# A change to a kernel

A Trainium2 kernel in Tile. Each change is traced through the code before it is run; then its result is given, and at the end why.

## The inputs

From the reference program:

~~~python
D_MODEL = 2048
BATCH = 1
SEQ = 256
DEPTH = 2
N_MIXERS = 2
N_ATTN_LAYERS = (DEPTH + N_MIXERS - 1) // N_MIXERS
N_RNN_LAYERS = DEPTH // N_MIXERS
GRID_W = 64
ROPE_THETA = 10000.0
HEAD_DIM = 128
N_Q_HEADS = D_MODEL // HEAD_DIM
N_KV_HEADS = 4
GQA_GROUP = N_Q_HEADS // N_KV_HEADS
Q_BLOCK = 128
ROPE_AXIS_DIM = HEAD_DIM // 2
ROPE_FREQS = ROPE_AXIS_DIM // 2
QKV_DIM = (N_Q_HEADS + 2 * N_KV_HEADS) * HEAD_DIM
D_RNN = D_MODEL
RNN_BLOCK_W = 256
RNN_BLOCKS = D_RNN // RNN_BLOCK_W
CONV_W = 4
CONV_LEFT = 2
CONV_RIGHT = CONV_W - 1 - CONV_LEFT
LRU_C = 8.0
D_FF = -(-8 * D_MODEL // (3 * 256)) * 256
EPS = 1e-6
kernel_name = "hybrid_axial_gqa_rglru_encoder"
_drawn_inputs = setup_inputs
def setup_inputs(seed: int = 0) -> dict:
    key = jax.random.key(seed)
    ks = jax.random.split(key, 24)
    f32 = jnp.float32
    def nrm(k, shape, fan_in):
        return jax.random.normal(k, shape, f32) * (fan_in ** -0.5)
    def small(k, shape, scale=0.01):
        return jax.random.normal(k, shape, f32) * scale
    u = jax.random.uniform(ks[15], (N_RNN_LAYERS, 2, D_RNN), f32, minval=0.9, maxval=0.999)
    s_lam = u ** (1.0 / LRU_C)
    rnn_lambda = jnp.log(s_lam) - jnp.log1p(-s_lam)
    return {
        "x": jax.random.normal(ks[0], (BATCH, SEQ, D_MODEL), f32),
        "norm_mix": 1.0 + small(ks[1], (DEPTH, D_MODEL), 0.02),
        "norm_ffn": 1.0 + small(ks[2], (DEPTH, D_MODEL), 0.02),
        "attn_w_qkv": nrm(ks[3], (N_ATTN_LAYERS, D_MODEL, QKV_DIM), D_MODEL),
        "attn_q_gain": 1.0 + small(ks[4], (N_ATTN_LAYERS, HEAD_DIM), 0.02),
        "attn_k_gain": 1.0 + small(ks[5], (N_ATTN_LAYERS, HEAD_DIM), 0.02),
        "attn_w_o": nrm(ks[6], (N_ATTN_LAYERS, N_Q_HEADS * HEAD_DIM, D_MODEL), N_Q_HEADS * HEAD_DIM),
        "rnn_w_in": nrm(ks[7], (N_RNN_LAYERS, D_MODEL, 2 * D_RNN), D_MODEL),
        "rnn_conv_w": nrm(ks[8], (N_RNN_LAYERS, CONV_W, D_RNN), CONV_W),
        "rnn_conv_b": small(ks[9], (N_RNN_LAYERS, D_RNN)),
        "rnn_w_a": nrm(ks[10], (N_RNN_LAYERS, 2, RNN_BLOCKS, RNN_BLOCK_W, RNN_BLOCK_W), RNN_BLOCK_W),
        "rnn_b_a": small(ks[11], (N_RNN_LAYERS, 2, D_RNN)),
        "rnn_w_i": nrm(ks[12], (N_RNN_LAYERS, 2, RNN_BLOCKS, RNN_BLOCK_W, RNN_BLOCK_W), RNN_BLOCK_W),
        "rnn_b_i": small(ks[13], (N_RNN_LAYERS, 2, D_RNN)),
        "rnn_lambda": rnn_lambda,
        "rnn_w_out": nrm(ks[14], (N_RNN_LAYERS, D_RNN, D_MODEL), D_RNN),
        "ffn_w_gate": nrm(ks[16], (DEPTH, D_MODEL, D_FF), D_MODEL),
        "ffn_w_up": nrm(ks[17], (DEPTH, D_MODEL, D_FF), D_MODEL),
        "ffn_w_down": nrm(ks[18], (DEPTH, D_FF, D_MODEL), D_FF),
    }
def setup_inputs(seed=0):
    import zlib
    import numpy as np
    out = dict(_drawn_inputs(seed))
    spreads = {}
    factors = {'norm_mix': 3.765,
     'norm_ffn': 2.669,
     'attn_q_gain': 8.0,
     'attn_k_gain': 8.0,
     'rnn_b_a': 44.938,
     'rnn_b_i': 32.626,
     'rnn_conv_b': 3.228}
    for name, (base, spread) in spreads.items():
        noise = np.random.default_rng([zlib.crc32(name.encode()), seed]).standard_normal(out[name].shape)
        drawn = base * np.exp(spread * noise) if base else spread * noise
        out[name] = __import__('jax').numpy.asarray(drawn.astype(out[name].dtype))
    for name, factor in factors.items():
        out[name] = (out[name] * factor).astype(out[name].dtype)
    return out
~~~

## The kernel

This version passes the check below.

~~~python
from contextlib import ExitStack
from functools import partial
import numpy as np
import concourse.bacc as bacc
import concourse.bass as bass
import concourse.tile as tile
from concourse import mybir
from concourse._compat import with_exitstack
from concourse.bass_utils import run_bass_kernel_spmd
F32 = mybir.dt.float32
F32R = mybir.dt.float32r
AF = mybir.ActivationFunctionType
ALU = mybir.AluOpType
AX = mybir.AxisListType
P = 128
S = 256
D = 2048
KT = D // P
NQ = 16
NKV = 4
GROUP = NQ // NKV
NBLK = 8
DFF = 5632
PARTS = [8, 8, 8, 8, 12]
UNIT = 4
SEVEN = (0, 3, 5)
FEWER = (0, 5)
FEW = (1, 2)
HALF = 8
CHUNK = HALF * P
WIDE = 512
RING = 5
MORE = 2
NW = D // WIDE
COMMON = {"nsq", "ssq", "nm", "nr", "rsq_s"}
EPS = 1e-6
LRU_C = 8.0
GRID_W = 64
WARM = 11
FIRST = 41
ONES = 2
NORM = 9
SPREAD = 26
ROTATE = (6, 10, 14, 18)
KEYS = (46, 49, 52, 55)
VALUE = 30
USUAL = (17, 22, 17, 8, 9)
EARLY = (32, 31, 30, 28, 26, 24)
LATE = ((10, 23, 15, 13, 9), (5, 18, 17, 9, 5))
GATE_BUFS = 4
WHEN = (18, 25, 32, 39, 42, 46, 50, 54, 58, 60, 62, 64, 66, 70, 74)
WHEN_FIRST = (28, 34, 40, 46, 49, 53, 57, 60, 62, 64, 66, 68, 70, 74, 78)
WHEN_LAST = (5, 9, 13, 17, 19, 20, 21, 24, 24, 25, 26, 27, 33, 39, 39)
PK = {}
_o = 0
for _n, _w in (
    ("norm_mix", 32), ("gains", 2), ("norm_ffn", 32), ("conv_w", 64), ("conv_b", 16),
    ("b_a", 32), ("b_i", 32), ("lam", 32),
):
    PK[_n] = _o
    _o += _w
PKW = _o
PK0 = 34
AXES = [64 * a + 32 * h + f for h in range(2) for a in range(2) for f in range(32)]
@with_exitstack
def trunk(ctx, tc, w, out):
    nc = tc.nc
    act, dve, pool, pe, sync = nc.scalar, nc.vector, nc.gpsimd, nc.tensor, nc.sync
    cst = ctx.enter_context(tc.tile_pool(name="cst", bufs=1))
    wp = ctx.enter_context(tc.tile_pool(name="wp", bufs=3))
    xp = ctx.enter_context(tc.tile_pool(name="xp", bufs=16))
    tp = ctx.enter_context(tc.tile_pool(name="tp", bufs=2))
    scope = [tp]
    ps_a = ctx.enter_context(tc.tile_pool(name="ps_a", bufs=4, space=bass.MemoryType.PSUM))
    ps_m = ctx.enter_context(tc.tile_pool(name="ps_m", bufs=4, space=bass.MemoryType.PSUM))
    uid = [0]
    def nm(s):
        uid[0] += 1
        return f"{s}_{uid[0]}"
    def tmp(tag, shape=(P, S), dt=F32, bufs=2):
        pl = tp if tag in COMMON else scope[-1]
        return pl.tile(list(shape), dt, tag=tag, name=nm(tag), bufs=bufs)
    newest = {}
    def follow(i, j):
        tc.add_manual_dep(
            i.ins, j.ins.name,
            mybir.DependencyInfo(mybir.DependencyClass.NoSync, mybir.DependencyReason.DATA),
            reason="order",
        )
    ring, held, ft = [0], [], []
    def parts(shape):
        n = ring[0] = (ring[0] + 1) % (RING + MORE)
        if ft and n >= RING:
            return [scope[-1].tile(shape, F32R, tag="x" + t, name=nm(t), bufs=MORE) for t in ("hi", "lo")]
        return [wp.tile(shape, F32R, tag=t, name=nm(t), bufs=RING) for t in ("hi", "lo")]
    def behind(key, i):
        if key in newest:
            follow(i, newest[key])
        newest[key] = i
    def load_half(src, pieces=1, then=None):
        raw = wp.tile([P, CHUNK], F32, tag="raw", name=nm("raw"), bufs=RING)
        hi, lo = parts([P, CHUNK])
        newest["load"] = sync.dma_start(out=raw.rearrange("p (a b) -> p a b", a=src.shape[1]), in_=src)
        for i in range(pieces):
            sl = slice(i * CHUNK // pieces, (i + 1) * CHUNK // pieces)
            if i == pieces - 1 and then:
                then()
            behind("cast", act.copy(hi[:, sl], raw[:, sl]))
            behind("rest", dve.tensor_tensor(lo[:, sl], raw[:, sl], hi[:, sl].bitcast(F32), ALU.subtract))
        for rule in held:
            rule[0] -= 1
            if rule[0] < 0:
                follow(newest[rule[1]], rule[2])
        return hi, lo
    def load_seven(srcs):
        raw = [wp.tile([P, 2, WIDE], F32, tag="raw", name=nm("raw"), bufs=RING) for _ in range(2)]
        for r, src in zip(raw, srcs):
            sync.dma_start(out=r, in_=src)
        (b11, b21), (b12, b22) = ([r[:, j, :] for j in range(2)] for r in raw)
        got = {}
        def two(src, names):
            hi, lo = parts([P, 2, WIDE]) if len(names) > 1 else [tmp(t, (P, 1, WIDE), F32R) for t in ("ohi", "olo")]
            behind("cast", act.copy(hi, src))
            for j, name in enumerate(names):
                got[name] = hi[:, j, :], lo[:, j, :]
            return lambda: behind("rest", dve.tensor_tensor(lo, src, hi[:].bitcast(F32), ALU.subtract))
        def add(o, x, y):
            behind("rest", dve.tensor_tensor(o, x, y, ALU.add))
        sums = [tmp("ws", (P, 2, WIDE)) for _ in range(2)]
        (t1, t3), (t2, t4) = ([t[:, j, :] for j in range(2)] for t in sums)
        two(raw[0], ("b11", "b21"))()
        add(t1, b11, b12)
        add(t3, b12, b22)
        two(raw[1][:, 1:, :], ("b22",))()
        first = two(sums[0], ("t1", "t3"))
        add(t2, t1, b22)
        add(t4, t2, b21)
        second = two(sums[1], ("t2", "t4"))
        first()
        second()
        return got
    def halves(src):
        return [src[:, a : a + HALF, :] for a in range(0, KT, HALF)]
    def pairs(src):
        return [src[c] for c in range(src.shape[0])]
    def out_order(src, late=1):
        groups = [pairs(src[g]) for g in range(NW)]
        return sum([g[:-late] for g in groups[:2]] + [g[-late:] for g in groups[:2]] + groups[2:], [])
    def ffn_plan():
        at = np.cumsum([0] + PARTS) // UNIT
        plan = [("unit", i) for i in range(at[1])]
        for p in range(len(PARTS) - 1):
            for n, i in enumerate(range(at[p + 1], at[p + 2])):
                plan.append(("unit", i))
                plan += [("down", (p, g)) for g in range(2 * n, min(2 * n + 2, NW))]
        return plan
    def ffn_order(l):
        seq = []
        for what, i in ffn_plan():
            if what == "down":
                seq += pairs(w[f"w_down{l}_{i[0]}"][i[1]])
                continue
            both = [(w[f"w_gate{l}"][i, c], w[f"w_up{l}"][i, c]) for c in range(KT // 2)]
            seq += sum(([b] if c in (FEWER if i in FEW else SEVEN) else list(b) for c, b in enumerate(both)), [])
        return seq + out_order(w[f"w_down{l}_{len(PARTS) - 1}"], UNIT // 2)
    order = [w["w_k"][i] for i in range(2 * KT // 4)]
    order += sum((halves(w["w_qv"][h % 20]) for h in range(NQ, NQ + 20)), [])
    order += out_order(w["w_o"]) + ffn_order(0)
    for b in range(-1, NBLK):
        xin = range(2 * b + 2, 2 * b + 4) if b + 1 < NBLK else []
        yin = range(KT + 2 * b, KT + 2 * b + 2) if b >= 0 else []
        both = [halves(w["w_in"][c]) for c in (*xin, *yin)]
        order += sum(zip(*both), ()) if b < 0 else sum(both, [])
    order += out_order(w["w_out"]) + ffn_order(1)
    taken = [0]
    def half():
        n = taken[0]
        taken[0] += 1
        if n == 0:
            return load_half(order[n], 2, partial(load_x, 0, 4))
        if n < KT // 2 and n % 2 == 0:
            load_x(2 * n, 4)
        if n == KT // 2 - 2:
            load_tables()
        got = (load_seven if isinstance(order[n], tuple) else load_half)(order[n])
        if n == KT // 2 + 1:
            follow(sync.dma_start(out=x_tm, in_=w["xt"]), newest["load"])
        g = n - KT // 2 - 2
        if 0 < g <= NW:
            follow(newest["cast"], newest["square"])
        if 0 <= g < NW:
            token_squares(g)
        return got
    def narrow():
        hi, lo = half()
        return [(hi[:, i * P : (i + 1) * P], lo[:, i * P : (i + 1) * P]) for i in range(HALF)]
    clock = [0]
    waiting = []
    def later(delay, fn):
        waiting.append((clock[0] + delay, fn))
    def step():
        clock[0] += 1
        due = [i for i, (t, _) in enumerate(waiting) if t <= clock[0]]
        if due:
            waiting.pop(due[0])[1]()
    def flush():
        while waiting:
            waiting.pop(0)[1]()
    def new_acc():
        return ps_a.tile([P, 2 * S], F32, tag="acc", name=nm("acc"))
    TURNED = ((0, 0), (0, 1), (1, 1), (1, 0))
    def blocks(acc, wt, xs, k0, total=KT):
        for i in range(0, len(wt), 2):
            last = k0 + i + 2 == total
            for n, (j, part) in enumerate(TURNED):
                k, w, stop = k0 + i + j, wt[i + j][part], last and n == 3
                if part:
                    pe.matmul(acc[:, S:], w, xs[k][:, :S], start=False, stop=stop)
                else:
                    pe.matmul(acc, w, xs[k], start=(k == 0), stop=stop)
                if n % 2:
                    step()
    def project(xs):
        acc = new_acc()
        for k0 in range(0, len(xs), HALF):
            blocks(acc, narrow(), xs, k0, len(xs))
        return acc
    def three(o, hi, lo, x, start, stop):
        pe.matmul(o, hi, x[:, :S], start=start, stop=False)
        pe.matmul(o, hi, x[:, S:], start=False, stop=False)
        pe.matmul(o, lo, x[:, :S], start=False, stop=stop)
    def project_sums(xs, n):
        banks = [new_acc() for _ in range(n)]
        for k0 in range(0, KT, HALF):
            wts = [narrow() for _ in banks]
            for i in range(0, HALF, HALF // n):
                for bank, wt in zip(banks, wts):
                    for k in range(k0 + i, k0 + i + HALF // n):
                        three(bank[:, :S], *wt[k - k0], xs[k], k == 0, k == KT - 1)
                        step()
        return [(bank[:, :S], bank[:, S:]) for bank in banks]
    def block(xs, k, a):
        return tuple(xs[k][:, s + a * P : s + (a + 1) * P] for s in (0, S))
    def product(o, x, wt, start, stop):
        (xh, xl), (wh, wl) = x, wt
        pe.matmul(o, xh, wh, start=start, stop=False)
        pe.matmul(o, xl, wh, start=False, stop=False)
        step()
        pe.matmul(o, xh, wl, start=False, stop=stop)
        step()
    def wide(accs, xs, k0, total, fresh=None):
        hi, lo = half()
        fresh = fresh or (k0 == 0, k0 == 0)
        for j in range(CHUNK // WIDE):
            k = k0 + j
            wh, wl = (t[:, j * WIDE : (j + 1) * WIDE] for t in (hi, lo))
            for a in range(2):
                product(accs[a], block(xs, k, a), (wh, wl), j == 0 and fresh[a], k == total - 1)
    def wide_project(xs, total, bank=new_acc):
        accs = [bank() for _ in range(2)]
        for k0 in range(0, total, 2):
            wide(accs, xs, k0, total)
        return accs
    def add_residual(g, accs, norm, store=False):
        for a in range(2):
            o = x_tm[:, a, g * WIDE : (g + 1) * WIDE]
            dve.tensor_tensor(o, o, accs[a], ALU.add)
            if store:
                sync.dma_start(out=out[:, a, g * WIDE : (g + 1) * WIDE], in_=o)
        if norm is not None:
            norm.add(g)
    def groups(xs, total, ready, between, done):
        front = [[new_acc() for _ in range(2)] for _ in range(2)]
        for accs in front:
            for k0 in range(0, ready, 2):
                wide(accs, xs, k0, total)
        between()
        for g in range(NW):
            for k0 in range(ready, total, 2) if g < 2 else ():
                wide(front[g], xs, k0, total)
            done(g, front[g] if g < 2 else wide_project(xs, total))
    def output(xs, norm, close):
        def between():
            flush()
            close()
        groups(xs, KT, KT - 2, between, partial(add_residual, norm=norm))
    def evac(acc, tag):
        t = tmp(tag, bufs=4)
        act.copy(t, acc[:, S:])
        dve.tensor_tensor(t, acc[:, :S], t, ALU.add)
        return t
    def split(dst, src):
        dve.tensor_copy(dst[:, :S], src)
        dve.tensor_tensor(dst[:, S:], src, dst[:, :S].bitcast(F32), ALU.subtract)
    x_tm = cst.tile([P, 2, D], F32, tag="x", name="x")
    ident = cst.tile([P, P], F32, tag="ident", name="ident")
    pk = cst.tile([P, PKW], F32, tag="pk", name="pk")
    at = ctx.enter_context(ExitStack())
    ap = at.enter_context(tc.tile_pool(name="ap", bufs=2))
    scope.append(ap)
    xq = [ap.tile([P, 4, S], F32, tag=f"xq{k}", name=f"xq{k}", bufs=1) for k in range(KT // 4)]
    cn = ap.tile([P, 2 * S], F32, tag="cn", name="cn", bufs=1)
    ones = cst.tile([P, P], F32, tag="ones", name="ones")
    act.dma_start(out=pk[:, :PK0], in_=w["pk"][:, :PK0])
    pool.memset(ones, 1.0)
    idle = ps_m.tile([P, P], F32, tag="pm", name=nm("pm"))
    for i in range(WARM):
        pe.matmul(idle, ones, ones, start=True, stop=True)
    rope_c, rope_s = cn[:, :S], cn[:, S:]
    def col(name, i):
        o = PK[name] + i
        return pk[:, o : o + 1]
    def turn_blocks(src, engines, own=None):
        turned = tmp("turned", (P, 2, WIDE), bufs=1)
        own = tmp("hid", (P, 2, WIDE), bufs=1) if own is None else own
        dve.transpose(turned, src)
        t = own.rearrange("p a (b c) -> p (a b) c", c=S)
        for i in range(4):
            of = turned[32 * i : 32 * i + 32].rearrange("p a (k j c) -> p k a j c", k=4, j=4)
            for j in range(4):
                to = t[32 * j : 32 * j + 32].rearrange("p k (a i c) -> p k a i c", a=2, i=4)
                eng = engines[(4 * i + j) % len(engines)]
                (eng.copy if eng is act else eng.tensor_copy)(to[:, :, :, i, :], of[:, :, :, j, :])
        return t
    class Norm:
        def __init__(self, gname, gofs):
            self.g = (gname, gofs)
            self.xs = []
            self.ss = tmp("ssq", (P, 2, NW))
            self.forms = {}
        def scale(self, src):
            k = len(self.xs)
            g = col(self.g[0], self.g[1] + k)
            t = xp.tile([P, 2 * S], F32R, tag="xg", name=nm("xg"), bufs=16)
            newest["xh"] = act.activation(t[:, :S], src, AF.Copy, scale=g)
            newest["xl"] = dve.scalar_tensor_tensor(
                t[:, S:], src, g, t[:, :S].bitcast(F32), ALU.mult, ALU.subtract
            )
            self.xs.append(t)
        def square(self, g, a):
            sq = tmp("nsq", (P, WIDE), bufs=1)
            o = x_tm[:, a, g * WIDE : (g + 1) * WIDE]
            return act.activation(sq, o, AF.Square, accum_out=self.ss[:, a, g : g + 1])
        def add(self, g):
            for a in range(2):
                self.square(g, a)
            if g == NW - 1:
                self.finish()
            self.turn(g, (act, pool) if g < NW - 1 else (dve, act, dve, pool))
            if g == NW - 1 and self.g[0] == "norm_mix":
                held.extend([[4, "cast", newest["xh"]], [4, "rest", newest["xl"]]])
        def turn(self, g, engines):
            t = turn_blocks(x_tm[:, :, g * WIDE : (g + 1) * WIDE], engines)
            for k in range(4):
                self.scale(t[:, k, :])
            for i in range(2):
                if self.g[0] == "norm_ffn" and 2 * g + i in SEVEN:
                    self.form(2 * g + i, t[:, 2 * i : 2 * i + 2, :])
        def form(self, c, src):
            v, t = (tmp(f"e{i}", (P, 2 * S), bufs=1).rearrange("p (a b) -> p a b", a=n) for i, n in ((0, 2), (1, 4)))
            for j in range(2):
                act.activation(v[:, j, :], src[:, j, :], AF.Copy, scale=col(self.g[0], self.g[1] + 2 * c + j))
            (a11, a21), (a12, a22) = ([v[:, j, a * P : (a + 1) * P] for a in range(2)] for j in range(2))
            for i, x, y, op in (
                (0, a21, a22, ALU.subtract), (1, a11, a21, ALU.subtract),
                (2, t[:, 0, :], a11, ALU.subtract), (3, a12, t[:, 2, :], ALU.add),
            ):
                pool.tensor_tensor(t[:, i, :], x, y, op)
            hi, lo = (tmp(f"f{n}", (P, 4, P), F32R, bufs=len(SEVEN)) for n in "hl")
            act.copy(hi, t)
            dve.tensor_tensor(lo, t, hi[:].bitcast(F32), ALU.subtract)
            self.forms[c] = [(hi[:, i, :], lo[:, i, :]) for i in range(4)]
        def mean(self):
            ms = tmp("nm", (P, 2))
            dve.tensor_reduce(ms, self.ss, AX.X, ALU.add)
            return ms
        def finish(self):
            ms = self.mean()
            dve.tensor_scalar(ms, ms, 1.0 / D, EPS, ALU.mult, ALU.add)
            self.r = rsqrt(ms, "nr")
        def spread(self):
            dg, pst = tmp("dg", bufs=1), ps_m.tile([P, 2 * S], F32, tag="pm", name=nm("pm"))
            for a in range(2):
                sl = slice(a * P, a * P + P)
                dve.tensor_scalar(dg[:, sl], ident, self.r[:, a : a + 1], None, ALU.mult)
                pe.matmul(pst[:, sl], ones, dg[:, sl], start=True, stop=True)
            self.row = tmp("row", bufs=1)
            act.copy(self.row, pst[:, :S])
    def rsqrt(v, tag):
        shape = v.shape
        r = tmp(tag, shape)
        t = tmp("rsq_t" if shape[1] == S else "rsq_s", shape)
        table_act(t, v, AF.Ln)
        table_act(r, t, AF.Exp, scale=-0.5)
        dve.tensor_tensor(t, v, r, ALU.mult)
        dve.scalar_tensor_tensor(t, t, -0.5, r, ALU.mult, ALU.mult)
        dve.scalar_tensor_tensor(r, t, 1.5, r, ALU.add, ALU.mult)
        return r
    prev = [None]
    def table_op(i):
        if prev[0] is not None:
            follow(i, prev[0])
        prev[0] = i
    def table_act(*a, **k):
        table_op(act.activation(*a, **k))
    def ln_exp_tables():
        table_op(act.preload_act_table_set("natural_log_exp_and_others"))
    ln_exp_tables()
    n0 = Norm("norm_mix", 0)
    def load_x(k0, n):
        a = k0 % 4
        sync.dma_start(out=xq[k0 // 4][:, a : a + n, :], in_=w["x"][:, k0 : k0 + n, :])
        for k in range(n):
            n0.scale(xq[k0 // 4][:, a + k, :])
    eb = ap.tile([P, S], F32, tag="eb", name="eb", bufs=1)
    ebt = ap.tile([P, 2], F32, tag="ebt", name="ebt", bufs=1)
    gq = ap.tile([P, 1], F32, tag="gq", name="gq", bufs=1)
    rope = []
    r_t = []
    def token_squares(g):
        for a in range(2):
            newest["square"] = n0.square(g, a)
            follow(newest["square"], newest["cast"])
    def load_tables():
        sync.dma_start(out=cn, in_=w["cn"][:, : 2 * S])
        sync.dma_start(out=ident, in_=w["cn"][:, 2 * S :])
        dve.tensor_scalar(gq, col("gains", 0), float(P) ** -0.5, None, ALU.mult)
        tabs = [ap.tile([P, S], F32, tag=f"rope{k}", name=f"rope{k}", bufs=1) for k in range(2)]
        for t, src in zip(tabs, (rope_c, rope_s)):
            act.activation(t, src, AF.Copy, scale=gq)
        for src in (rope_c, rope_s):
            act.activation(src, src, AF.Copy, scale=col("gains", 1))
        rope.extend([tabs, (rope_c, rope_s)])
    def first_rms():
        ms = n0.mean()
        dve.tensor_scalar(ebt, ms, EPS / D, EPS * EPS, ALU.mult, ALU.add)
        dg = eb
        for a in range(2):
            dve.tensor_scalar(dg[:, a * P : (a + 1) * P], ident, ebt[:, a : a + 1], None, ALU.mult)
        dve.tensor_scalar(ms, ms, 1.0 / D, EPS, ALU.mult, ALU.add)
        r_t.append(rsqrt(ms, "rt0"))
        keys_values()
        def over_tokens():
            pst = ps_m.tile([P, 2 * S], F32, tag="pm", name=nm("pm"))
            for a in range(2):
                sl = slice(a * P, a * P + P)
                pe.matmul(pst[:, sl], ones, dg[:, sl], start=True, stop=True)
            act.copy(eb, pst[:, :S])
        later(ONES, over_tokens)
    k_acc = [new_acc() for _ in range(NKV)]
    for i in range(2 * KT // 4):
        wt = narrow()
        for j in range(2):
            blocks(k_acc[2 * (i % 2) + j], wt[4 * j : 4 * j + 4], n0.xs, 4 * (i // 2))
    later(FIRST, first_rms)
    def rope_sum(y, tabs, dst, eng=pool):
        c, s = tabs
        b = tmp("hb")
        for i in range(2):
            j = 1 - i
            eng.tensor_tensor(b[64 * j : 64 * j + 64], y[64 * i : 64 * i + 64], s[64 * i : 64 * i + 64], ALU.mult)
        eng.tensor_tensor(dst, y, c, ALU.mult)
        eng.tensor_tensor(dst, dst, b, ALU.add)
    def key(h, acc):
        y = evac(acc, "hy")
        sq = tmp("hsq" if h < 2 else "hq")
        pair = tmp("pr", (P, 2, S)) if h % 2 == 0 else None
        kf.extend([pair[:, i, :] for i in range(2)] if pair is not None else [])
        def rotate():
            act.activation(sq, y, AF.Square)
            rope_sum(y, rope[1], kf[h], dve)
        def stage():
            pst = ps_m.tile([P, 2 * S], F32, tag="pm", name=nm("pm"))
            pe.matmul(pst[:, :S], ones, sq, start=True, stop=True)
            v = tmp("fg")
            dve.scalar_tensor_tensor(v, pst[:, :S], 1.0 / P, eb, ALU.mult, ALU.add)
            dve.tensor_tensor(kf[h], kf[h], rsqrt(v, "fu"), ALU.mult)
            split(kT[h], kf[h])
        later(ROTATE[h], rotate)
        later(KEYS[h], stage)
    kf = []
    kT, vt = [], []
    def keys_values():
        kv = [ap.tile([P, 2, 2 * S], F32R, tag=f"xq{k}", name=f"kv{k}", bufs=1) for k in range(KT // 4)]
        kT.extend(kv[h // 2][:, h % 2, :] for h in range(NKV))
        vt.extend(kv[2 + h // 2][:, h % 2, :].rearrange("p (a b d) -> p a b d", a=2, b=2) for h in range(NKV))
    for h in range(NKV):
        key(h, k_acc[h])
    def value(h, acc):
        t = evac(acc, "hy")
        def stage():
            pst = ps_m.tile([P, 2 * S], F32, tag="pm", name=nm("pm"))
            for a in range(2):
                pe.transpose(pst[:, a * P : (a + 1) * P], t[:, a * P : (a + 1) * P], ident)
            for a in range(2):
                src, r = pst[:, a * P : (a + 1) * P], r_t[0][:, a : a + 1]
                act.activation(vt[h][:, 0, a, :], src, AF.Copy, scale=r)
                dve.scalar_tensor_tensor(vt[h][:, 1, a, :], src, r, vt[h][:, 0, a, :].bitcast(F32), ALU.mult, ALU.subtract)
        later(VALUE, stage)
    for h in range(NKV):
        value(h, project(n0.xs))
    sync.dma_start(out=pk[:, PK0:], in_=w["pk"][:, PK0:])
    def attend(h, acc, dst):
        late = h >= NQ - 1
        eng = dve if late else pool
        d_sum, d_sc, d_turn, d_val, d_split = LATE[h - NQ] if h >= NQ - 2 else USUAL
        if h < len(EARLY):
            d_sc = EARLY[h]
        g = h // GROUP
        y = evac(acc, "hy")
        q = tmp("hq")
        rope_sum(y, rope[0], q, eng)
        qs = tmp("qs", (P, 2 * S), F32R)
        ms = tmp("ms", (P, 2))
        def sums():
            yt = ps_m.tile([P, 2, P], F32, tag="pm", name=nm("pm"))
            for a in range(2):
                pe.transpose(yt[:, a, :], y[:, a * P : (a + 1) * P], ident)
            for a in range(2):
                act.activation(yt[:, a, :], yt[:, a, :], AF.Square, accum_out=ms[:, a : a + 1])
        def scores():
            sc = ps_m.tile([P, 2, S], F32, tag="pm", name=nm("pm"))
            for a in range(2):
                three(sc[:, a, :], qs[:, a * P : (a + 1) * P], qs[:, S + a * P : S + (a + 1) * P], kT[g], True, True)
            v = tmp("hv2", (P, 2))
            dve.scalar_tensor_tensor(v, ms, 1.0 / P, ebt, ALU.mult, ALU.add)
            f = rsqrt(v, "hf2")
            mx = tmp("mx", (P, 2))
            dve.tensor_reduce(mx, sc, AX.X, ALU.max, negate=True)
            dve.tensor_tensor(mx, mx, f, ALU.mult)
            pr = tmp("pr", (P, 2, S))
            sm = tmp("sm", (P, 2))
            for a in range(2):
                o = slice(a, a + 1)
                table_act(pr[:, a, :], sc[:, a, :], AF.Exp, bias=mx[:, o], scale=f[:, o], accum_out=sm[:, o])
            rs = tmp("rs", (P, 2))
            dve.reciprocal(rs, sm)
            for a in range(2):
                dve.tensor_scalar(pr[:, a, :], pr[:, a, :], rs[:, a : a + 1], None, ALU.mult)
            def turn():
                pt = ps_m.tile([P, 2, S], F32, tag="pm", name=nm("pm"))
                for b in range(2):
                    for a in range(2):
                        pe.transpose(pt[:, b, a * P : (a + 1) * P], pr[:, a, b * P : (b + 1) * P], ident)
                pT = tmp("pT", (P, 2, 2 * S), F32R)
                act.copy(pT[:, :, :S], pt)
                dve.tensor_tensor(pT[:, :, S:], pt, pT[:, :, :S].bitcast(F32), ALU.subtract)
                def values():
                    po = ps_m.tile([P, 2 * S], F32, tag="pm", name=nm("pm"))
                    for b in range(2):
                        three(po[:, :S], vt[g][:, 0, b, :], vt[g][:, 1, b, :], pT[:, b, :], b == 0, b == 1)
                    split(dst, po[:, :S])
                later(d_val, values)
            later(d_turn, turn)
        later(d_split, partial(split, qs, q))
        later(d_sum, sums)
        later(d_sc, scores)
    def act_four():
        return xp.tile([P, UNIT, 2 * S], F32R, tag="act", name=nm("act"), bufs=4)
    def act_tiles(n):
        return [t[:, i, :] for t in [act_four() for _ in range(n // UNIT)] for i in range(UNIT)]
    o_t = act_tiles(NQ)
    for h in range(NQ):
        attend(h, project(n0.xs), o_t[h])
    cs = cst.tile([P, 32], F32, tag="cs", name="cs")
    ncs = cst.tile([P, 32], F32, tag="ncs", name="ncs")
    def decay_constants():
        lam = pk[:, PK["lam"] : PK["lam"] + 32]
        e, s, s2, q = (tmp(f"lr{i}", (P, 32), bufs=1) for i in range(4))
        dve.tensor_scalar(s, lam, -1.0, None, ALU.mult)
        dve.tensor_tensor(e, lam, s, ALU.max)
        table_act(e, e, AF.Exp, scale=-1.0)
        dve.tensor_scalar(s2, e, 2.0, None, ALU.add)
        dve.reciprocal(s2, s2)
        dve.tensor_tensor(e, e, s2, ALU.mult)
        dve.tensor_tensor(s2, e, e, ALU.mult)
        dve.tensor_scalar(q, s2, 2.0 / 15.0, 2.0 / 13.0, ALU.mult, ALU.add)
        for d in (11, 9, 7, 5, 3, 1):
            dve.tensor_tensor(q, q, s2, ALU.mult)
            dve.tensor_scalar(q, q, 2.0 / d, None, ALU.add)
        dve.tensor_tensor(q, q, e, ALU.mult)
        dve.scalar_tensor_tensor(q, s, 0.0, q, ALU.max, ALU.add)
        dve.tensor_scalar(cs, q, LRU_C, None, ALU.mult)
        dve.tensor_scalar(ncs, q, -LRU_C, None, ALU.mult)
    def begin_ffn():
        scope.pop()
        ft.append(ExitStack())
        scope.append(ft[0].enter_context(tc.tile_pool(name="fp", bufs=2)))
    def end_attention():
        decay_constants()
        at.close()
        begin_ffn()
    nf = Norm("norm_ffn", 0)
    output(o_t, nf, end_attention)
    def ffn(norm, nxt):
        def bank():
            return ps_m.tile([P, 2 * S], F32, tag="pm", name=nm("pm"))
        def unit(seven):
            xs, r = norm.xs, [norm.r[:, a : a + 1] for a in range(2)]
            m1, p5, p7, p6 = (bank() for _ in range(4))
            c11, c21, c12, c22 = (new_acc() for _ in range(4))
            for c in range(KT // 2):
                if c not in seven:
                    wide((c11, c21), xs, 2 * c, KT, (False, False))
                    wide((c12, c22), xs, 2 * c, KT, (False, c == 1))
                    continue
                wt, first, end = half(), c == seven[0], c == seven[-1]
                n1, n3, n2, n4 = norm.forms[c]
                a11, a12, a22 = block(xs, 2 * c, 0), block(xs, 2 * c + 1, 0), block(xs, 2 * c + 1, 1)
                for o, x, y in (
                    (m1, a11, "b11"), (c11, a12, "b21"), (c12, n4, "b22"), (p5, n1, "t1"),
                    (p7, n3, "t3"), (p6, n2, "t2"), (c21, a22, "t4"),
                ):
                    product(o, x, wt[y], first, end and any(o is m for m in (m1, p5, p7, p6)))
                if end:
                    base, v, u, x = (tmp(f"e{i}", (P, 2 * S), bufs=1) for i in range(4))
                    act.copy(base, m1)
                    dve.tensor_tensor(u, base, p6, ALU.add)
                    dve.tensor_tensor(v, u, p5, ALU.subtract)
                    dve.tensor_tensor(u, u, p7, ALU.add)
                    dve.tensor_tensor(x, u, p5, ALU.subtract)
            h = tmp("hid", (P, 2, 2 * S), bufs=1)
            for o, y, b in ((base, base, c11), (u, u, c21)):
                dve.tensor_tensor(o, y, b, ALU.add)
            for a, (o, y, b) in enumerate(((base, v, c12), (u, x, c22))):
                table_act(o, o, AF.Silu, scale=r[a])
                dve.tensor_tensor(h[:, a, :], b, y, ALU.subtract)
                dve.scalar_tensor_tensor(h[:, a, :], h[:, a, :], r[a], o, ALU.mult, ALU.mult)
            t, ht = act_four(), turn_blocks(h, (act,), h)
            act.copy(t[:, :, :S], ht)
            dve.tensor_tensor(t[:, :, S:], ht, t[:, :, :S].bitcast(F32), ALU.subtract)
            return [t[:, k, :] for k in range(UNIT)]
        hid = [[] for _ in PARTS]
        ends = np.cumsum(PARTS) // UNIT
        for what, i in ffn_plan():
            if what == "unit":
                hid[int(np.searchsorted(ends, i, "right"))] += unit(FEWER if i in FEW else SEVEN)
            else:
                add_residual(i[1], wide_project(hid[i[0]], PARTS[i[0]], bank), None)
        if nxt is not None:
            ln_exp_tables()
        groups(hid[-1], PARTS[-1], PARTS[-1] - UNIT, lambda: None, partial(add_residual, norm=nxt, store=nxt is None))
        scope.pop()
        ft.pop().close()
    nr = Norm("norm_mix", KT)
    ffn(nf, nr)
    rt = ctx.enter_context(ExitStack())
    scope.append(rt.enter_context(tc.tile_pool(name="rp", bufs=2)))
    later(SPREAD, nr.spread)
    def conv_branch(ct, bank):
        acc, run = bank
        b = tmp("cb", (P, S + 4))
        pool.memset(b[:, 0:2], 0.0)
        pool.memset(b[:, S + 2 : S + 4], 0.0)
        dve.tensor_tensor(b[:, 2 : S + 2], acc, nr.row, ALU.mult)
        xc = tmp("xc", bufs=4)
        act.activation(run, b[:, 0:S], AF.Identity, bias=col("conv_b", ct), scale=col("conv_w", ct))
        for k in range(1, 4):
            o = xc if k == 3 else run
            dve.scalar_tensor_tensor(o, b[:, k : k + S], col("conv_w", KT * k + ct), run, ALU.mult, ALU.add)
        xs = tmp("xs", (P, 2 * S), F32R, bufs=4)
        split(xs, xc)
        return xc, xs
    def gelu_branch(ct):
        acc, y = project_sums(nr.xs, 1)[0]
        if ct >= KT - 2:
            y = tmp("gl")
        dve.tensor_tensor(y, acc, nr.row, ALU.mult)
        return y
    gate_w = {}
    def load_gates(n):
        if n >= 4 * NBLK:
            return
        b, g = divmod(n, 4)
        lo = tmp("glo", (P, 4, P), F32R, bufs=GATE_BUFS)
        hi = tmp("ghi", (P, 4, P), F32R, bufs=GATE_BUFS)
        raw = tmp("graw", (P, 4, P), bufs=GATE_BUFS)
        sync.dma_start(out=raw, in_=w["w_gates"][b, :, 4 * g : 4 * g + 4, :])
        pool.tensor_copy(hi, raw)
        pool.tensor_tensor(lo, raw, hi[:].bitcast(F32), ALU.subtract)
        gate_w[n] = hi, lo
    class Block:
        def __init__(self, b):
            self.b = b
            self.eng = pool if b < NBLK - 1 else dve
            self.xcs, self.ys = [], []
            self.gate, self.th, self.hs = {}, {}, {}
        def gelu(self):
            for y in self.ys:
                table_act(y, y, AF.Gelu_apprx_tanh)
        def gates(self, g):
            b = self.b
            hi, lo = gate_w.pop(4 * b + g)
            pst = ps_m.tile([P, 2 * S], F32, tag="pm", name=nm("pm"))
            for j in range(2):
                o = pst[:, j * S : (j + 1) * S]
                for k in range(2):
                    m = 2 * k + j
                    x = self.xcs[k][1]
                    three(o, hi[:, m, :], lo[:, m, :], x, k == 0, k == 1)
            load_gates(4 * b + g + GATE_BUFS)
            for j in range(2):
                bias = col("b_a" if g < 2 else "b_i", (g % 2) * KT + 2 * b + j)
                sg = tmp(f"sg{g}")
                table_act(sg, pst[:, j * S : (j + 1) * S], AF.Sigmoid, bias=bias)
                if g >= 2:
                    pool.tensor_tensor(sg, sg, self.xcs[j][0], ALU.mult)
                else:
                    self.th[g, j] = pst[:, j * S : (j + 1) * S]
                    c = g * KT + 2 * b + j
                    table_act(self.th[g, j], sg, AF.Tanh, scale=cs[:, c : c + 1])
                self.gate[g, j] = sg
        def decay(self, d, j):
            a, th, c = self.gate[d, j], self.th[d, j], d * KT + 2 * self.b + j
            table_act(a, a, AF.Exp, scale=ncs[:, c : c + 1])
            q = tmp("sq", bufs=4)
            act.activation(q, a, AF.Square)
            dve.scalar_tensor_tensor(th, q, 1.0, th, ALU.add, ALU.mult)
        def scan(self, d, j):
            a, th = self.gate[d, j], self.th[d, j]
            table_act(th, th, AF.Sqrt)
            dve.tensor_tensor(th, th, self.gate[2 + d, j], ALU.mult)
            h = tmp("h", bufs=4)
            if d == 0:
                dve.tensor_tensor_scan(h, a, th, 0.0, ALU.mult, ALU.add)
            else:
                dve.tensor_tensor_scan(h[:, ::-1], a[:, ::-1], th[:, ::-1], 0.0, ALU.mult, ALU.add)
                self.eng.tensor_tensor(self.hs[j], self.hs[j], h, ALU.add)
            self.hs.setdefault(j, h)
        def finish(self, j):
            y = self.ys[j]
            dve.tensor_tensor(y, self.hs[j], y, ALU.mult)
            split(g_t[2 * self.b + j], y)
    g_t = act_tiles(KT)
    units = [(d, j) for j in range(2) for d in range(2)]
    blk = nxt = None
    for b in range(-1, NBLK):
        blk, nxt = nxt, Block(b + 1) if b + 1 < NBLK else None
        if b > 0:
            held.clear()
        if blk:
            work = [partial(blk.gates, g) for g in range(4)]
            work += [partial(blk.decay, *u) for u in units]
            work += [partial(blk.scan, *u) for u in units]
            work += [blk.gelu] + [partial(blk.finish, j) for j in range(2)]
            when = WHEN_LAST if not nxt else WHEN if b else WHEN_FIRST
            for t, fn in zip(when, work):
                later(t, fn)
        if nxt:
            banks = [] if blk else project_sums(nr.xs, 2)
            nxt.xcs = [
                conv_branch(2 * b + 2 + i, banks[i] if banks else project_sums(nr.xs, 1)[0]) for i in range(2)
            ]
            if not blk:
                for g in range(GATE_BUFS):
                    load_gates(g)
        if blk:
            blk.ys = [gelu_branch(2 * b + i) for i in range(2)]
    def end_recurrence():
        ln_exp_tables()
        rt.close()
        begin_ffn()
    nf = Norm("norm_ffn", KT)
    output(g_t, nf, end_recurrence)
    ffn(nf, None)
def _tiles(a):
    k, n = a.shape
    return np.ascontiguousarray(a.reshape(k // P, P, n // P, P).transpose(2, 1, 0, 3))
def _wide(a):
    k, n = a.shape
    return np.ascontiguousarray(a.reshape(k // (2 * P), 2, P, n // WIDE, WIDE).transpose(3, 0, 2, 1, 4))
def _feat(a):
    return a.reshape(-1, P).T
def _consts():
    f = np.float32
    nf = P // 4
    freqs = f(10000.0) ** (-np.arange(nf, dtype=f) / f(nf))
    p = np.array(AXES)
    t = np.arange(S)
    axis, half, fr = p // 64, (p % 64) // 32, freqs[p % 32]
    pos = np.where(axis[:, None] == 0, (t // GRID_W)[None, :], (t % GRID_W)[None, :]).astype(f)
    ang = pos * fr[:, None]
    sgn = np.where(half == 0, f(1.0), f(-1.0))[:, None]
    eye = np.eye(P, dtype=f)
    return np.ascontiguousarray(np.concatenate([np.cos(ang), np.sin(ang) * sgn, eye], 1).astype(f))
def kernel(**inp):
    inp = {k: np.asarray(v) for k, v in inp.items()}
    pk = np.concatenate(
        [
            _feat(inp["norm_mix"]), np.stack([inp["attn_q_gain"][0], inp["attn_k_gain"][0]], 1)[AXES],
            _feat(inp["norm_ffn"]), _feat(inp["rnn_conv_w"][0]),
            _feat(inp["rnn_conv_b"][0]), _feat(inp["rnn_b_a"][0]), _feat(inp["rnn_b_i"][0]),
            _feat(inp["rnn_lambda"][0]),
        ],
        1,
    )
    w_qkv = inp["attn_w_qkv"][0]
    heads = np.arange((NQ + NKV) * P).reshape(-1, P)[:, AXES].reshape(-1)
    w_qk, w_v = w_qkv[:, heads], w_qkv[:, (NQ + NKV) * P :]
    w_k = w_qk[:, NQ * P :].reshape(4, 4, P, 2, 2, P).transpose(0, 3, 2, 4, 1, 5)
    w_k = np.ascontiguousarray(w_k).reshape(8, P, HALF, P)
    arr = {
        "x": np.ascontiguousarray(inp["x"][0].reshape(S, KT, P).transpose(2, 1, 0)),
        "xt": np.ascontiguousarray(inp["x"][0].reshape(2, P, D).transpose(1, 0, 2)),
        "pk": np.ascontiguousarray(pk),
        "cn": _consts(),
        "w_qv": _tiles(np.concatenate([w_qk[:, : NQ * P], w_v], 1)),
        "w_k": w_k,
        "w_o": _wide(inp["attn_w_o"][0]),
        "w_in": _tiles(inp["rnn_w_in"][0]),
        "w_out": _wide(inp["rnn_w_out"][0]),
    }
    gates = np.concatenate([inp["rnn_w_a"][0], inp["rnn_w_i"][0]], 0)
    gates = gates.reshape(4, NBLK, 2, P, 2, P).transpose(1, 3, 0, 2, 4, 5)
    arr["w_gates"] = np.ascontiguousarray(gates).reshape(NBLK, P, 16, P)
    for l in range(2):
        for m in ("gate", "up"):
            arr[f"w_{m}{l}"] = _wide(inp[f"ffn_w_{m}"][l])
        r0 = 0
        for p, n in enumerate(PARTS):
            arr[f"w_down{l}_{p}"] = _wide(inp["ffn_w_down"][l][r0 * P : (r0 + n) * P])
            r0 += n
    nc = bacc.Bacc("TRN2", target_bir_lowering=False, num_devices=1)
    w = {n: nc.dram_tensor(f"in_{n}_dram", a.shape, F32, kind="ExternalInput").ap() for n, a in arr.items()}
    out = nc.dram_tensor("out_0_dram", (P, 2, D), F32, kind="ExternalOutput").ap()
    with tile.TileContext(nc, schedule_with_timeline_sim=True) as tc:
        with tc.manual_schedule(engines={mybir.EngineType.PE}):
            trunk(tc, w, out)
    r = run_bass_kernel_spmd(nc, [{f"in_{n}_dram": a for n, a in arr.items()}], core_ids=[0])
    got = np.asarray(r.results[0]["out_0_dram"])
    return np.ascontiguousarray(got.transpose(1, 0, 2)).reshape(1, S, D)
~~~

## The check

Each version is built for the chip and then run in the instruction-level simulator with its race detector on. The run must end, and the outputs must be finite and agree with the reference within bounds. A version can fail by a data race, a semaphore race, a deadlock, NaN or inf, wrong values, a read of memory that it has not written, or a refusal by the build. The simulator fills memory that was never written with NaN and refuses most reads of bytes that still belong to an earlier tile. Tile gives a tile its slot at its first write; tiles of one tag take their slots in the order in which the code first writes them, while other ready work may be reordered; a deadlock over slots is found when the kernel is built.

## Change 1, to the kernel above

~~~diff
--- before.py
+++ after.py
@@ -23,16 +23,15 @@
 DFF = 5632
 PARTS = [8, 8, 8, 8, 12]
 UNIT = 4
-SEVEN = (0, 3, 5)
-FEWER = (0, 5)
-FEW = (1, 2)
+SEVEN = (0, 1, 3, 5)
+FEWER = {0: (0, 3, 5), 1: (1, 5), 2: (1, 5)}
 HALF = 8
 CHUNK = HALF * P
 WIDE = 512
 RING = 5
 MORE = 2
 NW = D // WIDE
-COMMON = {"nsq", "ssq", "nm", "nr", "rsq_s"}
+COMMON = {"ssq", "nm", "nr", "rsq_s"}
 EPS = 1e-6
 LRU_C = 8.0
 GRID_W = 64
@@ -161,7 +160,7 @@
                 seq += pairs(w[f"w_down{l}_{i[0]}"][i[1]])
                 continue
             both = [(w[f"w_gate{l}"][i, c], w[f"w_up{l}"][i, c]) for c in range(KT // 2)]
-            seq += sum(([b] if c in (FEWER if i in FEW else SEVEN) else list(b) for c, b in enumerate(both)), [])
+            seq += sum(([b] if c in (FEWER.get(i, SEVEN)) else list(b) for c, b in enumerate(both)), [])
         return seq + out_order(w[f"w_down{l}_{len(PARTS) - 1}"], UNIT // 2)
     order = [w["w_k"][i] for i in range(2 * KT // 4)]
     order += sum((halves(w["w_qv"][h % 20]) for h in range(NQ, NQ + 20)), [])
@@ -311,8 +310,8 @@
         o = PK[name] + i
         return pk[:, o : o + 1]
     def turn_blocks(src, engines, own=None):
-        turned = tmp("turned", (P, 2, WIDE), bufs=1)
-        own = tmp("hid", (P, 2, WIDE), bufs=1) if own is None else own
+        turned = tmp("one", (P, 2, WIDE), bufs=1)
+        own = tmp("two", (P, 2, WIDE), bufs=1) if own is None else own
         dve.transpose(turned, src)
         t = own.rearrange("p a (b c) -> p (a b) c", c=S)
         for i in range(4):
@@ -338,7 +337,7 @@
             )
             self.xs.append(t)
         def square(self, g, a):
-            sq = tmp("nsq", (P, WIDE), bufs=1)
+            sq = tmp("nsq" if not ft else "form", (P, WIDE), bufs=1 if not ft else 2)
             o = x_tm[:, a, g * WIDE : (g + 1) * WIDE]
             return act.activation(sq, o, AF.Square, accum_out=self.ss[:, a, g : g + 1])
         def add(self, g):
@@ -357,7 +356,7 @@
                 if self.g[0] == "norm_ffn" and 2 * g + i in SEVEN:
                     self.form(2 * g + i, t[:, 2 * i : 2 * i + 2, :])
         def form(self, c, src):
-            v, t = (tmp(f"e{i}", (P, 2 * S), bufs=1).rearrange("p (a b) -> p a b", a=n) for i, n in ((0, 2), (1, 4)))
+            v, t = (tmp("form", (P, 2 * S)).rearrange("p (a b) -> p a b", a=n) for n in (2, 4))
             for j in range(2):
                 act.activation(v[:, j, :], src[:, j, :], AF.Copy, scale=col(self.g[0], self.g[1] + 2 * c + j))
             (a11, a21), (a12, a22) = ([v[:, j, a * P : (a + 1) * P] for a in range(2)] for j in range(2))
@@ -613,19 +612,19 @@
                 ):
                     product(o, x, wt[y], first, end and any(o is m for m in (m1, p5, p7, p6)))
                 if end:
-                    base, v, u, x = (tmp(f"e{i}", (P, 2 * S), bufs=1) for i in range(4))
+                    one, h = (tmp(n, (P, 2, WIDE), bufs=1) for n in ("one", "two"))
+                    (base, u), (v, x) = ([t[:, a, :] for a in range(2)] for t in (one, h))
                     act.copy(base, m1)
                     dve.tensor_tensor(u, base, p6, ALU.add)
                     dve.tensor_tensor(v, u, p5, ALU.subtract)
                     dve.tensor_tensor(u, u, p7, ALU.add)
                     dve.tensor_tensor(x, u, p5, ALU.subtract)
-            h = tmp("hid", (P, 2, 2 * S), bufs=1)
             for o, y, b in ((base, base, c11), (u, u, c21)):
                 dve.tensor_tensor(o, y, b, ALU.add)
             for a, (o, y, b) in enumerate(((base, v, c12), (u, x, c22))):
                 table_act(o, o, AF.Silu, scale=r[a])
-                dve.tensor_tensor(h[:, a, :], b, y, ALU.subtract)
-                dve.scalar_tensor_tensor(h[:, a, :], h[:, a, :], r[a], o, ALU.mult, ALU.mult)
+                dve.tensor_tensor(y, b, y, ALU.subtract)
+                dve.scalar_tensor_tensor(y, y, r[a], o, ALU.mult, ALU.mult)
             t, ht = act_four(), turn_blocks(h, (act,), h)
             act.copy(t[:, :, :S], ht)
             dve.tensor_tensor(t[:, :, S:], ht, t[:, :, :S].bitcast(F32), ALU.subtract)
@@ -634,7 +633,7 @@
         ends = np.cumsum(PARTS) // UNIT
         for what, i in ffn_plan():
             if what == "unit":
-                hid[int(np.searchsorted(ends, i, "right"))] += unit(FEWER if i in FEW else SEVEN)
+                hid[int(np.searchsorted(ends, i, "right"))] += unit(FEWER.get(i, SEVEN))
             else:
                 add_residual(i[1], wide_project(hid[i[0]], PARTS[i[0]], bank), None)
         if nxt is not None:
~~~

### Trace

1. The diff in order.
 - `SEVEN` becomes `(0, 1, 3, 5)`. `FEWER` becomes a dict by unit, with unit 0 on `(0, 3, 5)`, units 1 and 2 on `(1, 5)`, and the rest on `SEVEN`. `FEW` goes.
 - `COMMON` loses `"nsq"`, so that tag goes to `scope[-1]`.
 - `ffn_order` and the `unit(...)` call both use `FEWER.get(i, SEVEN)`.
 - `turn_blocks` uses tags `"one"` and `"two"` in place of `"turned"` and `"hid"`.
 - `square` takes `"nsq"` while `ft` is empty, otherwise `"form"` with two slots.
 - `form` takes `v` and `t` from `"form"`.
 - In `unit`, `base, u` are halves of a `"one"` tile and `v, x` are halves of `h`, a `"two"` tile. The last arithmetic runs in place on `y`.

2. Is the weight order still the one consumed? `ffn_order` emits a tuple for `c in FEWER.get(i, SEVEN)`. `unit` calls `half()` once for such a `c`, and for any other `c` calls `wide` twice, each with one `half()`. Unit 1 emits gate, up at c=0, a tuple at c=1, and so on, and takes the same. The leftover names `FEW` and `i in FEW` are gone from both places. The sequences agree.

3. Do the forms exist for every c used? `turn` calls `form` when `2 * g + i in SEVEN`, hence c = 0 and 1 at g=0, c=3 at g=1, c=5 at g=2. Tags `fh` and `fl` have `bufs=len(SEVEN)`, now 4, and each norm writes four. Every tuple in `FEWER` is a subset of these, so each `norm.forms[c]` is filled before the units start.

4. Space in the `fp` pool. Gone: `turned` 4 KiB, `hid` 4 KiB, and `e0` to `e3` at 2 KiB each, 16 KiB in all. New: `one` 4, `two` 4, `form` 2 x 2 = 4, which is 12 KiB. `fh` and `fl` grow by one 2 KiB slot each, 4 KiB. The total is level, and `nsq` leaves `tp` (2 KiB) for `ap`. No growth.

5. Can the slots deadlock? In `unit`, `one` is last read by the `scalar_tensor_tensor` on `o`. Then `turn_blocks(h, (act,), h)` makes a new `"one"` whose first write is `dve.transpose(turned, src)`, later on the same queue than those reads. `own` is `h`, so no second `"two"` is asked for. In `Norm.add`, two `"form"` tiles serve the squares, whose only access is their activation; then `v` and `t` take both slots. The reads of `v` and `t` are all issued before the next pair is written. No cycle appears.

6. In-place arithmetic: with `y` = `v`, `base` has become `base + c11`, then Silu is applied; `v` becomes `c12 - v`, then `(v * r) * o`. The old code wrote the same values into `h[:, a, :]`, and `v` is now `h[:, 0, :]`, `x` is `h[:, 1, :]`. `x` reads `u` before `u` gains `c21`, as the text orders it. Each DVE instruction has at most one PSUM input. The values agree.

7. Is every PSUM bank of `unit` opened by a first matmul with `start=True`? The unchanged lines are `wide((c11, c21), xs, 2 * c, KT, (False, False))`, `wide((c12, c22), xs, 2 * c, KT, (False, c == 1))`, and `first = c == seven[0]` in the products. In `wide`, `fresh = fresh or (...)` keeps `(False, False)`, since a non-empty tuple is true, so `j == 0 and fresh[a]` is False.

 Unit 0, `(0, 3, 5)`: c=0 opens `m1, c11, c12, p5, p7, p6, c21` with `first` True. c=1 is not in the tuple, so `(False, True)` opens `c22`. All eight are opened.

8. Unit 1, `(1, 5)`: at c=0 the branch `c not in seven` is taken. Its very first matmul goes into `c11` with `start=False`, then `c21`, `c12` and `c22` likewise, because `c == 1` is False. These are four fresh tiles from `new_acc()`, in the four slots of `ps_a`. Unit 0's `c11, c21, c12, c22` held them, each with all 512 columns written.

 The PSUM page of the Trainium skill says a matmul without `first_mm` adds where the written bit is set. Unit 0 set them on every column, with M = 128. So unit 1's first matmul reads and adds onto unit 0's sums, which are bytes of an earlier tile.

9. Does the later part mend it? At c=1, `first` is True, so `c11`, `c12` and `c21` are opened there. That overwrites everything c=0 put in, so the gate and up contributions of rows 0 to 255 for those three are lost. `c22` is not among the products, and `c == 1` never reaches `wide` since 1 is in the tuple. It is therefore never opened, and unit 0's `c22` remains in the sum. The numbers are wrong on every schedule.

10. Units 3 to 10 use `SEVEN = (0, 1, 3, 5)`. c=0 opens seven banks, c=1 runs the products, and c=2 reaches `wide((c12, c22), ...)` with `c == 1` False. `c22` again accumulates, unopened, onto the previous content of its slot. Only unit 0 of each layer is right.

11. Weighing. The fault is certain: `unit` still keys the opening of `c22` to c=1 and of the others to `seven[0]`, and both assumptions are broken by the new tuples. The first thing met is unit 1's c=0 matmul into `c11`, an accumulate that reads a bank still holding unit 0's tile. The check refuses such a read, which would come before any output is compared. Should the accumulate not be counted as a read, the values would still be wrong through the stale `c22` and the lost c=0 terms. The forecast is a stale read first, with wrong values the nearest alternative.

Verdict before the run: it reads memory that it has not written, or goes out of bounds (chance of passing: 2 in 100).

### Result

The version read memory that it had not written, or went out of bounds.

~~~text
RuntimeError: Attempt to read data for psum tensor acc_756_3617 (id: 119) accessed memory that's potentially conflicting with
  - acc_678_3252 (line 209, id: 111)
~~~

## Trying a fix

Steps 7 to 10 of the trace found this. The refused read is for `acc_756_3617` (id 119), likely the `c11` of step 8. The conflicting tile `acc_678_3252` (id 111), made at line 209, is likely its predecessor from unit 0. Each bank must open at its own first use.

~~~diff
--- before.py
+++ after.py
@@ -601,6 +601,6 @@
             for c in range(KT // 2):
                 if c not in seven:
-                    wide((c11, c21), xs, 2 * c, KT, (False, False))
-                    wide((c12, c22), xs, 2 * c, KT, (False, c == 1))
+                    wide((c11, c21), xs, 2 * c, KT, (c == 0, c == 0))
+                    wide((c12, c22), xs, 2 * c, KT, (c == 0, c == min(set(range(KT // 2)) - set(seven))))
                     continue
                 wt, first, end = half(), c == seven[0], c == seven[-1]
@@ -611,5 +611,6 @@
                     (p7, n3, "t3"), (p6, n2, "t2"), (c21, a22, "t4"),
                 ):
-                    product(o, x, wt[y], first, end and any(o is m for m in (m1, p5, p7, p6)))
+                    inner = any(o is m for m in (m1, p5, p7, p6))
+                    product(o, x, wt[y], first if inner else c == 0, end and inner)
                 if end:
                     one, h = (tmp(n, (P, 2, WIDE), bufs=1) for n in ("one", "two"))
~~~

`c11`, `c21` and `c12` now open at c=0 in either branch, `c22` at the first c outside `seven` (1, 0 or 2), and `m1`, `p5`, `p7`, `p6` at `seven[0]`. No bank is opened twice or left unopened. No tile or slot is added, and the failing version already built. The remaining risks are a fault hidden behind the early stop and rounding from the additional seven-product steps; both look small. Chance of passing: 87 in 100.

The patched version passed the check.

The pass confirms that all eight banks of every unit now open at their own first matmul, with values within bounds; the patched version was not run on a chip. It cures the fault: it changes only start flags, adds no order, and gives up neither an overlap nor any part of the change. The pass does not prove the `wide` and `product` hunks one by one. No other place to mend shows.

## Why change 1 failed

The deciding rule is from the PSUM page of the Trainium skill: a matmul without `first_mm` adds where the written bit is set and overwrites where it is clear. Before the change both tuples began at 0 and omitted 1. `first` therefore opened seven banks at c=0, and `c == 1` opened `c22`. The new `(1, 5)` omits 0, so in unit 1 nothing opened the four `acc` banks before the c=0 matmuls.

A chip (not run) would be harmed: in unit 1, unit 0's sums would be added silently. For `c11`, `c21` and `c12` the c=1 start would then discard the c=0 terms, while `c22` would keep the stale sum.

The trace in hindsight. Step 8 decided it, with the `(False, False)` that unit 1 passes to `wide` at c=0. Steps 9 and 10 hold as well, and the patched version answers them by opening `c11`, `c21` and `c12` only at c=0, and `c22` at the first c outside `seven`. One side claim is false: step 3 says "each norm writes four", but `turn` calls `form` only for `"norm_ffn"`, so `nr`, a `"norm_mix"` norm, writes none. The result settles step 11's doubt whether an accumulating matmul counts as a read. It leaves the wrong values of steps 9 and 10 unshown by any run. No step rested on left-out lines.

To carry over. When a change alters which loop indices take which branch, list for each accumulation group in PSUM its first matmul under every new index tuple. Where a group has its bank to itself and its region was not set to 0 first, check that this matmul carries `start=True` and that no later one of the group does while the group's sum is still needed.
